# Finer-grained waits at the start, around the output projection, in the expert scatter and in the final layer norm and store of a hybrid layer kernel

A Trainium2 kernel in raw Bass, reviewed for correctness before it was run.

## The reference

~~~python
import math
import jax, jax.numpy as jnp
from jax import lax
import numpy as np
D_MODEL = 1024
BATCH = 1
SEQ = 256
DEPTH = 1
D_RNN = 1024
RNN_BLOCKS = 16
RNN_BW = D_RNN // RNN_BLOCKS
CONV_W = 4
LRU_C = 8.0
N_HEADS = 8
HEAD_DIM = 128
D_ATT = N_HEADS * HEAD_DIM
KV_RANK = 256
IDX_HEADS = 8
IDX_DIM = 64
TOPK_MAX = 256
Q_BLOCK = 128
N_BUCKETS = 32
MAX_DIST = 128
N_EXPERTS = 16
N_GROUPS = 4
EXPERTS_PER_GROUP = N_EXPERTS // N_GROUPS
TOP_K_EXPERTS = 2
D_EXPERT = 512
ALPHA = (2 * DEPTH) ** 0.25
BETA = (8 * DEPTH) ** -0.25
LN_EPS = 1e-5
RMS_EPS = 1e-6
SPLITS = (D_RNN, D_RNN, D_ATT, KV_RANK, IDX_HEADS * IDX_DIM, IDX_DIM, IDX_HEADS, D_MODEL, D_MODEL)
D_IN = sum(SPLITS)
SPLIT_AT = tuple(int(v) for v in np.cumsum(SPLITS)[:-1])
kernel_name = "hybrid_rglru_dsa_groupmoe_deepnorm"
def layer_norm(x, g, b):
    xf = x.astype(jnp.float32)
    mu = jnp.mean(xf, axis=-1, keepdims=True)
    var = jnp.mean(jnp.square(xf - mu), axis=-1, keepdims=True)
    return ((xf - mu) * lax.rsqrt(var + LN_EPS) * g + b).astype(x.dtype)
def rms_norm(x, g):
    xf = x.astype(jnp.float32)
    return (xf * lax.rsqrt(jnp.mean(jnp.square(xf), axis=-1, keepdims=True) + RMS_EPS) * g).astype(x.dtype)
def causal_depthwise_conv(x, w, b):
    S = x.shape[1]
    xp = jnp.pad(x, ((0, 0), (CONV_W - 1, 0), (0, 0)))
    return b + sum(w[k] * xp[:, k:k + S] for k in range(CONV_W))
def rg_lru(x, w_a, b_a, w_x, b_x, lam):
    B, S, _ = x.shape
    xb = x.reshape(B, S, RNN_BLOCKS, RNN_BW)
    r = jax.nn.sigmoid(jnp.einsum('bsgi,gij->bsgj', xb, w_a).reshape(B, S, D_RNN) + b_a)
    i = jax.nn.sigmoid(jnp.einsum('bsgi,gij->bsgj', xb, w_x).reshape(B, S, D_RNN) + b_x)
    log_a = (-LRU_C * r.astype(jnp.float32)) * jax.nn.softplus(-lam.astype(jnp.float32))
    a = jnp.exp(log_a)
    u = jnp.sqrt(-jnp.expm1(2.0 * log_a)) * (i * x).astype(jnp.float32)
    def combine(left, right):
        a_l, b_l = left
        a_r, b_r = right
        return a_l * a_r, a_r * b_l + b_r
    _, h = lax.associative_scan(combine, (a, u), axis=1)
    return h.astype(x.dtype)
def t5_bucket(dist):
    max_exact = N_BUCKETS // 2
    d = jnp.maximum(dist, 0)
    large = max_exact + (jnp.log(jnp.maximum(d, 1).astype(jnp.float32) / max_exact)
                         / math.log(MAX_DIST / max_exact) * (N_BUCKETS - max_exact)).astype(jnp.int32)
    large = jnp.minimum(large, N_BUCKETS - 1)
    return jnp.where(d < max_exact, d, large)
def dsa_attention(q, c_kv, q_idx, k_idx, w_idx, w_uk, w_uv, rel_bias):
    B, S = c_kv.shape[:2]
    n_keep = min(TOPK_MAX, S // 4)
    nb = S // Q_BLOCK
    q_lat = jnp.einsum('bshd,hcd->bshc', q, w_uk) * (HEAD_DIM ** -0.5)
    key_pos = jnp.arange(S, dtype=jnp.int32)
    def blocks(a):
        return jnp.swapaxes(a.reshape(B, nb, Q_BLOCK, *a.shape[2:]), 0, 1)
    def one_block(args):
        blk, ql, qi, wi = args
        t = blk * Q_BLOCK + jnp.arange(Q_BLOCK, dtype=jnp.int32)
        sc = jax.nn.relu(jnp.einsum('bqhd,bsd->bqhs', qi, k_idx))
        sc = jnp.einsum('bqhs,bqh->bqs', sc, wi).astype(jnp.float32)
        causal = key_pos[None, :] <= t[:, None]
        sc = jnp.where(causal[None], sc, -jnp.inf)
        _, idx = lax.top_k(sc, n_keep)
        valid = idx <= t[None, :, None]
        kv = jax.vmap(lambda c, ix: c[ix])(c_kv, idx)
        logits = jnp.einsum('bqhc,bqkc->bhqk', ql, kv).astype(jnp.float32)
        bias = rel_bias[t5_bucket(t[None, :, None] - idx)]
        logits = logits + jnp.moveaxis(bias, -1, 1).astype(jnp.float32)
        logits = jnp.where(valid[:, None], logits, -1e30)
        p = jax.nn.softmax(logits, axis=-1).astype(kv.dtype)
        return jnp.einsum('bhqk,bqkc->bqhc', p, kv)
    o_lat = lax.map(one_block, (jnp.arange(nb, dtype=jnp.int32), blocks(q_lat), blocks(q_idx), blocks(w_idx)))
    o_lat = jnp.swapaxes(o_lat, 0, 1).reshape(B, S, N_HEADS, KV_RANK)
    o = jnp.einsum('bshc,hcd->bshd', o_lat, w_uv)
    return o.reshape(B, S, D_ATT)
def token_mixer(x, w_in, conv_w, conv_b, lru_wa, lru_ba, lru_wx, lru_bx, lru_lambda,
                kv_norm, w_uk, w_uv, proj_rnn, proj_att, w_out, rel_bias):
    B, S, _ = x.shape
    h = x @ w_in
    x_rnn, g_rnn, q, c_kv, q_idx, k_idx, w_idx, gate_rnn, gate_att = jnp.split(h, SPLIT_AT, axis=-1)
    xr = causal_depthwise_conv(x_rnn, conv_w, conv_b)
    y_rnn = rg_lru(xr, lru_wa, lru_ba, lru_wx, lru_bx, lru_lambda) * jax.nn.gelu(g_rnn)
    y_att = dsa_attention(q.reshape(B, S, N_HEADS, HEAD_DIM), rms_norm(c_kv, kv_norm),
                          q_idx.reshape(B, S, IDX_HEADS, IDX_DIM) * (IDX_DIM ** -0.5), k_idx,
                          w_idx * (IDX_HEADS ** -0.5), w_uk, w_uv, rel_bias)
    merged = jax.nn.sigmoid(gate_rnn) * (y_rnn @ proj_rnn) + jax.nn.sigmoid(gate_att) * (y_att @ proj_att)
    return merged @ w_out
def grouped_moe(x, w_router, router_bias, w_gate, w_up, w_down):
    B, S, D = x.shape
    tok = x.reshape(B * S, D)
    aff = jax.nn.sigmoid((tok @ w_router).astype(jnp.float32))
    sel = aff + router_bias.astype(jnp.float32)
    grp = sel.reshape(-1, N_GROUPS, EXPERTS_PER_GROUP)
    grp_score = jnp.sum(lax.top_k(grp, TOP_K_EXPERTS)[0], axis=-1)
    g_best = jnp.argmax(grp_score, axis=-1)
    in_group = (jnp.arange(N_EXPERTS) // EXPERTS_PER_GROUP)[None, :] == g_best[:, None]
    _, e_idx = lax.top_k(jnp.where(in_group, sel, -jnp.inf), TOP_K_EXPERTS)
    g = jnp.take_along_axis(aff, e_idx, axis=-1)
    g = g / jnp.sum(g, axis=-1, keepdims=True)
    combine = jnp.sum(jax.nn.one_hot(e_idx, N_EXPERTS, dtype=jnp.float32) * g[..., None], axis=1)
    out = jnp.zeros_like(tok)
    for e in range(N_EXPERTS):
        he = jax.nn.silu(tok @ w_gate[e]) * (tok @ w_up[e])
        out = out + combine[:, e:e + 1].astype(tok.dtype) * (he @ w_down[e])
    return out.reshape(B, S, D)
def setup_inputs(seed: int = 0) -> dict:
    key = jax.random.key(seed)
    ks = jax.random.split(key, 24)
    f32 = jnp.float32
    L = DEPTH
    def nrm(k, shape, scale):
        return jax.random.normal(k, shape, f32) * scale
    u = jax.random.uniform(ks[9], (L, D_RNN), f32, 0.9, 0.999)
    a0 = u ** (1.0 / LRU_C)
    lru_lambda = jnp.log(a0) - jnp.log1p(-a0)
    return {
        "x": nrm(ks[0], (BATCH, SEQ, D_MODEL), 1.0),
        "w_in": nrm(ks[1], (L, D_MODEL, D_IN), D_MODEL ** -0.5),
        "conv_w": nrm(ks[2], (L, CONV_W, D_RNN), CONV_W ** -0.5),
        "conv_b": nrm(ks[3], (L, D_RNN), 0.01),
        "lru_wa": nrm(ks[4], (L, RNN_BLOCKS, RNN_BW, RNN_BW), RNN_BW ** -0.5),
        "lru_ba": nrm(ks[5], (L, D_RNN), 0.01),
        "lru_wx": nrm(ks[6], (L, RNN_BLOCKS, RNN_BW, RNN_BW), RNN_BW ** -0.5),
        "lru_bx": nrm(ks[7], (L, D_RNN), 0.01),
        "lru_lambda": lru_lambda,
        "kv_norm": 1.0 + nrm(ks[8], (L, KV_RANK), 0.02),
        "w_uk": nrm(ks[10], (L, N_HEADS, KV_RANK, HEAD_DIM), KV_RANK ** -0.5),
        "w_uv": nrm(ks[11], (L, N_HEADS, KV_RANK, HEAD_DIM), KV_RANK ** -0.5),
        "proj_rnn": nrm(ks[12], (L, D_RNN, D_MODEL), D_RNN ** -0.5),
        "proj_att": nrm(ks[13], (L, D_ATT, D_MODEL), D_ATT ** -0.5),
        "w_out": nrm(ks[14], (L, D_MODEL, D_MODEL), BETA * D_MODEL ** -0.5),
        "ln1_g": 1.0 + nrm(ks[15], (L, D_MODEL), 0.02),
        "ln1_b": nrm(ks[16], (L, D_MODEL), 0.01),
        "w_router": nrm(ks[17], (D_MODEL, N_EXPERTS), D_MODEL ** -0.5),
        "router_bias": nrm(ks[18], (N_EXPERTS,), 0.01),
        "exp_w_gate": nrm(ks[19], (L, N_EXPERTS, D_MODEL, D_EXPERT), D_MODEL ** -0.5),
        "exp_w_up": nrm(ks[20], (L, N_EXPERTS, D_MODEL, D_EXPERT), D_MODEL ** -0.5),
        "exp_w_down": nrm(ks[21], (L, N_EXPERTS, D_EXPERT, D_MODEL), BETA * D_EXPERT ** -0.5),
        "ln2_g": 1.0 + nrm(ks[22], (L, D_MODEL), 0.02),
        "ln2_b": nrm(ks[23], (L, D_MODEL), 0.01),
        "rel_bias": nrm(jax.random.fold_in(key, 99), (N_BUCKETS, N_HEADS), 0.1),
    }
def reference(x, w_in, conv_w, conv_b, lru_wa, lru_ba, lru_wx, lru_bx, lru_lambda, kv_norm,
              w_uk, w_uv, proj_rnn, proj_att, w_out, ln1_g, ln1_b, w_router, router_bias,
              exp_w_gate, exp_w_up, exp_w_down, ln2_g, ln2_b, rel_bias):
    for l in range(DEPTH):
        mix = token_mixer(x, w_in[l], conv_w[l], conv_b[l], lru_wa[l], lru_ba[l], lru_wx[l], lru_bx[l],
                          lru_lambda[l], kv_norm[l], w_uk[l], w_uv[l], proj_rnn[l], proj_att[l], w_out[l],
                          rel_bias)
        x = layer_norm(ALPHA * x + mix, ln1_g[l], ln1_b[l])
        ffn = grouped_moe(x, w_router, router_bias, exp_w_gate[l], exp_w_up[l], exp_w_down[l])
        x = layer_norm(ALPHA * x + ffn, ln2_g[l], ln2_b[l])
    return x
_drawn_inputs = setup_inputs
def setup_inputs(seed=0):
    import zlib
    import numpy as np
    out = dict(_drawn_inputs(seed))
    spreads = {}
    factors = {'conv_b': 11.475,
     'lru_ba': 192.604,
     'lru_bx': 64.0,
     'kv_norm': 8.0,
     'ln2_g': 22.71,
     'ln2_b': 46.606,
     'rel_bias': 4.384,
     'ln1_b': 3.211}
    for name, (base, spread) in spreads.items():
        noise = np.random.default_rng([zlib.crc32(name.encode()), seed]).standard_normal(out[name].shape)
        drawn = base * np.exp(spread * noise) if base else spread * noise
        out[name] = __import__('jax').numpy.asarray(drawn.astype(out[name].dtype))
    for name, factor in factors.items():
        out[name] = (out[name] * factor).astype(out[name].dtype)
    return out
~~~

## The kernel before

This version passed the check below.

Parts that the change does not touch are left out, as marked.

~~~python
from contextlib import ExitStack
import numpy as np
import concourse.bass as bass
from concourse import mybir
F32 = mybir.dt.float32
F32R = mybir.dt.float32r
I32 = mybir.dt.int32
U32 = mybir.dt.uint32
ALU = mybir.AluOpType
ACT = mybir.ActivationFunctionType
AX = mybir.AxisListType
P = 128
D = 1024
S = 256
KC = D // P
TT = S // P
HEADS = 8
HD = 128
RANK = 256
CC = RANK // P
IDX_HEADS = 8
IDX_DIM = 64
KEEP = 64
CONV = 4
LRU_C = 8.0
BUCKETS = 32
MAX_DIST = 128
EXPERTS = 16
GROUPS = 4
PER_GROUP = EXPERTS // GROUPS
FF = 512
FC = FF // P
ALPHA = 2.0 ** 0.25
LN_EPS = 1e-5
RMS_EPS = 1e-6
SLOTS = 64
PAIRS = EXPERTS // 2
ROUNDS = S // SLOTS
SUBS = 4
SUB = 1024
VEC_PARTS = ((0, 2, 3), (0, 2))
POOL_PARTS = ((1,), (1, 3))
DEPTH = 2 * SUBS
U0, G1, D0, U1, G0_NEXT, D1, U0_NEXT = 1, 2, 3, 4, 5, 6, 7
PER_PAIR = 6
# ... lines 46 to 49 left out
FILL = -3.0e38
TAKEN = -3.4e38
RING = 8
SPREAD_BANKS = (7, 2, 3, 4)
BANKS = 4
# ... lines 55 to 65 left out
PIECES = mixer_pieces()
PIECE_AT = {key: i for i, key in enumerate(PIECES)}
LOADS = [(i, min(2, len(PIECES) - i)) for i in range(0, len(PIECES), 2)]
# ... lines 69 to 77 left out
JOBS = mixer_jobs()
JOB_AT = {key: j for j, key in enumerate(JOBS)}
SCORE_HEADS = [(0, 2, 4, 6), (1, 3, 5, 7), (0, 2), (1, 3), (4, 6), (5, 7)]
EARLY = (8, 11, 14, 17)
BY_DVE = {"ckv", "q", "v", "pr", "pa"}
def emptied_count(j):
    mine = JOBS[j][0] in BY_DVE
    return mine, sum((k in BY_DVE) == mine for k, _ in JOBS[:j + 1])
# ... lines 86 to 89 left out
def hybrid_layer(nc, x, xT, wp, w_widx, conv_w, conv_b, lru_w, lru_ba, lru_bx, lam, kvn, ln1_g, ln1_b,
                 w_router, router_bias, w_gate, w_up, w_down, ln2_g, ln2_b, rel_bias, bucket_hot, out):
    with ExitStack() as ctx:
        def sb(name, shape, dt=F32):
            return ctx.enter_context(nc.sbuf_tensor(name, shape, dt))
        def next_address():
            return -(-nc.sbuf_base // 32) * 32
        def sem(name):
            return ctx.enter_context(nc.semaphore(name))
        scratch = nc.dram_tensor("bias_scratch", [HEADS, 3 * P], F32, kind="Internal").ap()
        NPAGE = 10
# ... lines 101 to 191 left out
        hst = sb("hst", [P, 2, 8])
        stats = sb("stats", [P, TT, 2, 6])
        mv = sb("mv", [P, TT, 4])
        rt = sb("rt", [P, TT, 96])
        cnt = sb("cnt", [P, 4])
        cnt_i = sb("cnt_i", [P, 4], I32)
        tmpm = lg[:, 0, 0:S]
        ps = [ctx.enter_context(nc.psum_tensor(f"ps{i}", [P, 512], F32)) for i in range(8)]
        s_small = sem("small_loaded")
        s_xT = sem("xT_loaded")
        s_lruw = sem("lruw_loaded")
        s_lruz = sem("lruw_zeroed")
        s_ring = [sem(f"ring_loaded{i}") for i in range(RING // 2)]
        s_x = sem("x_loaded")
        s_bvec = sem("bias_vector")
        s_bput = sem("bias_stored")
        s_toep = sem("toeplitz_loaded")
        s_tfp = sem("toeplitz_in_psum")
        s_tf = sem("toeplitz_ready")
        s_ln1 = sem("ln1_vectors")
        s_ln2 = sem("ln2_vectors")
        s_const = sem("constants")
        s_job = sem("job_done")
        s_actE = sem("emptied_by_act")
        s_dveE = sem("emptied_by_dve")
        s_sq = sem("ckv_squares")
        s_ms = sem("ckv_mean_squares")
# ... lines 219 to 275 left out
        s_ye = sem("y_half_copied")
        s_ys = sem("y_ready")
        s_gp = sem("spread_in_psum")
        s_g = sem("spread_ready")
        s_sp4 = sem("spread_out_in_psum")
        s_start = sem("accumulator_started")
        s_ac = sem("accumulated")
        s_fin = sem("result_ready")
        s_out = sem("result_stored")
        s_v = sem("vector_chain")
        s_a = sem("scalar_chain")
        s_p = sem("pool_chain")
        SMALL = 14
        block = ctx.enter_context(nc.Block())
        def piece(i):
            return ring[:, i % RING, :]
        def expert_ap(u, p, e):
            src = (w_gate, w_up, w_down)[u]
            return src[bass.ds(p * 2 + e, 1), :, :].rearrange("o p a -> (o p) a")
        @block.sync
        def _(sp_e):
            sp_e.dma_start(xT_sb, xT).then_inc(s_xT, 16)
            def ring_load(n):
                i, m = LOADS[n]
                if i >= RING:
                    sp_e.wait_ge(s_job, jobs_to_free(i + m - 1 - RING))
                sp_e.dma_start(ring[:, i % RING:i % RING + m, :],
                               wp[i:i + m, :, :].rearrange("a p b -> p a b")).then_inc(s_ring[n % 4], 16)
            ring_load(0)
            for dst, src in ((widx_w[:, :, :], w_widx), (cw, conv_w), (cb, conv_b), (ba, lru_ba), (bx, lru_bx),
                             (lam_sb, lam), (kvn_sb, kvn), (router_w[:, :, :], w_router), (relb[:, :], rel_bias),
                             (bhot, bucket_hot), (rb_sb[:, :], router_bias.partition_broadcast(P))):
                sp_e.dma_start(dst, src).then_inc(s_small, 16)
            for n in (1, 2, 3):
                ring_load(n)
            sp_e.wait_ge(s_lruz, 1)
            for par in range(2):
                for m in range(2):
                    sp_e.dma_start(lruw[64 * par:64 * par + 64, :, m, 64 * par:64 * par + 64],
                                   lru_w[par, m].rearrange("i c j -> i c j")).then_inc(s_lruw, 16)
            for n in range(4, len(LOADS)):
                ring_load(n)
                if n == 6:
                    sp_e.wait_ge(s_bvec, 1)
# ... lines 320 to 323 left out
                if LOADS[n][0] <= PIECE_AT[("gr", 2)] < LOADS[n][0] + 2:
                    sp_e.wait_ge(s_conv, KC)
                    sp_e.wait_ge(s_bput, 16)
                    sp_e.dma_start(toep_rev, bass.AP(tensor=scratch.tensor, offset=scratch.offset,
                                                     ap=[[1, P], [3 * P, HEADS], [1, S]])).then_inc(s_toep, 16)
                if LOADS[n][0] <= PIECE_AT[("wo", 0)] < LOADS[n][0] + 2:
                    sp_e.wait_ge(s_job, JOB_AT[("q", HEADS - 1)] + 1)
                    sp_e.dma_start(x_sb, x.rearrange("(t p) d -> p t d", p=P)).then_inc(s_x, 16)
                    sp_e.wait_ge(s_bm, HEADS)
                    sp_e.dma_start(lnv[:, 0, :], ln1_g.partition_broadcast(P)).then_inc(s_ln1, 16)
                    sp_e.dma_start(lnv[:, 1, :], ln1_b.partition_broadcast(P)).then_inc(s_ln1, 16)
            sp_e.wait_ge(s_dveE, emptied_count(JOB_AT[("pa", KC - 1)])[1])
            sp_e.dma_start(ew[1][1][:, :], expert_ap(1, 0, 1)).then_inc(s_wl[1][1], 16)
            sp_e.wait_ge(s_wo, 2 * TT)
            sp_e.dma_start(ew[1][2][:, :], expert_ap(2, 0, 1)).then_inc(s_wl[1][2], 16)
            sp_e.dma_start(ln2v[:, 0, :], ln2_g.partition_broadcast(P)).then_inc(s_ln2, 16)
            sp_e.dma_start(ln2v[:, 1, :], ln2_b.partition_broadcast(P)).then_inc(s_ln2, 16)
            def load_pair(n, p, g0, d1=D1):
                for e, u, place in ((0, 0, g0), (0, 1, U0), (1, 0, G1), (0, 2, D0), (1, 1, U1), (1, 2, d1)):
                    sp_e.wait_ge(s_sub, n * (SUBS * PER_PAIR) + (SUBS * (place + 1) + DEPTH))
                    sp_e.dma_start(ew[e][u][:, :], expert_ap(u, p, e)).then_inc(s_wl[e][u], 16)
            def load_round(b):
                load_pair(PAIRS * b, 1, 0)
                with sp_e.Fori(1, PAIRS - 1) as p:
                    load_pair(p + PAIRS * b, p + 1, -1)
            load_round(0)
            sp_e.wait_ge(s_cnt, 1)
            def further(b):
                with sp_e.If(sp_e.value_load(cnt_i[0:1, b:b + 1], min_val=0, max_val=1)):
                    load_pair(PAIRS * b - 1, 0, -1, D1 - 1)
                    load_round(b)
                    if b + 1 < ROUNDS:
                        further(b + 1)
            further(1)
            sp_e.wait_ge(s_fin, 1)
            sp_e.dma_start(out[0:P, :], acc[:, 0, :]).then_inc(s_out, 16)
            sp_e.wait_ge(s_fin, 2)
            sp_e.dma_start(out[P:S, :], acc[:, 1, :]).then_inc(s_out, 16)
            sp_e.wait_ge(s_out, 32)
        @block.gpsimd
        def _(pool):
            pool.memset(page(T_), 0.0).then_inc(s_lruz, 1)
            pool.memset(ident[:, :], 0.0).then_inc(s_p, 1)
            pool.memset(flip[:, :], 0.0).then_inc(s_p, 1)
            pool.memset(before[:, :], 1.0).then_inc(s_p, 1)
            pool.memset(causal[:, :], 0.0).then_inc(s_p, 1)
            pool.memset(ones[:, :], 1.0).then_inc(s_const, 1)
            pool.wait_ge(s_p, 4)
            pool.affine_select(out=flip[:, :], in_=flip[:, :], compare_op=ALU.not_equal, fill=1.0, base=1 - P,
                               pattern=[[1, P]], channel_multiplier=1).then_inc(s_const, 1)
            pool.affine_select(out=ident[:, :], in_=ident[:, :], compare_op=ALU.not_equal, fill=1.0, base=0,
# ... lines 375 to 388 left out
            def low(n, e, u, place):
                for r in POOL_PARTS[u == 2]:
                    pool.wait_ge(s_hi, n * (SUBS * PER_PAIR) + (SUBS * place + r + 1))
                    pool.tensor_tensor(lo[e][u][:, r * SUB:(r + 1) * SUB], ew[e][u][:, r * SUB:(r + 1) * SUB],
                                       whi[:, place % 2 * SUBS + r, :].bitcast(F32), ALU.subtract).then_inc(s_lop, 1)
            def pair(n, last=False):
                low(n, 0, 1, U0)
                low(n, 1, 0, G1)
                low(n, 0, 2, D0)
                low(n, 1, 1, U1)
                if not last:
                    low(n, 0, 0, G0_NEXT)
                low(n, 1, 2, D1 - 1 if last else D1)
            def all_pairs(b):
                low(PAIRS * b, 0, 0, 0)
# ... lines 404 to 416 left out
        def _(act):
# ... lines 418 to 485 left out
            for h in range(HEADS + 1):
# ... lines 487 to 493 left out
                if h >= 1:
# ... lines 495 to 499 left out
                    act.activation(oT[:, h - 1, :], ps[7][:, 0:S], ACT.Copy).then_inc(s_o, 1)
            def high(n, e, u, place, parts=range(SUBS)):
                act.wait_ge(s_wl[e][u], (n + 1 if place in (G0_NEXT, U0_NEXT) and e == 0 and u < 2 else n) * 16 + 16)
                for r in parts:
                    act.wait_ge(s_sub, n * (SUBS * PER_PAIR) + (SUBS * place + r + 1))
# ... lines 505 to 513 left out
            def gate_half(n, e, place):
                product_done(n, place)
                m = n + 1 if place == G0_NEXT else n
                act.wait_ge(s_he, m * 2 + (e + 1))
                act.activation(gsb, ps[0][SLOTS:P, :], ACT.Copy).then_inc(s_fg, 1)
# ... lines 519 to 535 left out
            def pair(n, par, first=False, last=False):
                if not first:
                    y_half(n - 1, 1, D1)
                silu(n, 0)
                high(n, 1, 0, G1)
                up_half(n, 0, U0)
                high(n, 0, 2, D0)
                gate_half(n, 1, G1)
                high(n, 1, 1, U1, (0, 1))
                hidden_T(n, 0)
                if not last:
                    gathered(n + 1, 0, 1 - par)
                    gathered(n + 1, 1, 1 - par)
                high(n, 1, 1, U1, (2, 3))
                silu(n, 1)
                y_half(n, 0, D0)
                if last:
                    high(n, 1, 2, D1 - 1)
                    up_half(n, 1, U1)
                else:
                    high(n, 0, 0, G0_NEXT)
                    up_half(n, 1, U1)
                    high(n, 1, 2, D1)
                hidden_T(n, 1)
                if last:
                    y_half(n, 1, D1 - 1)
                else:
                    gate_half(n, 0, G0_NEXT)
                    high(n, 0, 1, U0_NEXT)
            def all_pairs(b):
                n = PAIRS * b
                if b:
                    high(n, 0, 0, 0)
                    high(n, 0, 1, U0)
                gathered(n, 0, 0)
                gathered(n, 1, 0)
                gate_half(n, 0, 0)
                pair(n, 0, first=True)
                with act.Fori(1, PAIRS - 1, 2) as p:
                    pair(p + n, 1)
                    pair(p + (n + 1), 0)
                pair(n + PAIRS - 1, 1, last=True)
            def deviation(t):
                act.wait_ge(s_var, t + 1)
# ... lines 580 to 587 left out
            act.wait_ge(s_wo, 2 * TT)
            high(0, 0, 0, 0, (0, 1))
            deviation(1)
            high(0, 0, 0, 0, (2, 3))
            x1_T(1)
            for t in range(TT):
                act.wait_ge(s_rl, t + 1)
                act.activation(rt[:, t, 0:EXPERTS], ps[6 + t][:, 0:EXPERTS], ACT.Sigmoid).then_inc(s_aff, 1)
            high(0, 0, 1, U0)
            act.activation(stat[:, 8:9], ones[:, 0:1], ACT.Silu)
            for t in range(TT):
                act.activation(acc[:, t, :], x1[:, t, :], ACT.Copy, scale=ALPHA).then_inc(s_start, 1)
            all_pairs(0)
            def further(b):
                with act.If(act.value_load(cnt_i[0:1, b:b + 1], min_val=0, max_val=1)):
                    all_pairs(b)
                    if b + 1 < ROUNDS:
                        further(b + 1)
            further(1)
            for t in range(TT):
                act.wait_ge(s_var, TT + t + 1)
                act.activation(mv[:, t, 2:3], mv[:, t, 2:3], ACT.Sqrt).then_inc(s_std, 1)
        @block.tensor
        def _(pe):
            def need(kind, c):
                i = PIECE_AT[(kind, c)]
                n = i // 2
                pe.wait_ge(s_ring[n % 4], 16 * (n // 4 + 1))
                return piece(i)
            def start_job(kind, c):
                j = JOB_AT[(kind, c)]
                if j >= BANKS:
                    by_dve, n = emptied_count(j - BANKS)
                    pe.wait_ge(s_dveE if by_dve else s_actE, n)
                return ps[j % BANKS]
            for free, count in ((s_htp, 1), (s_sp4, 1), (s_sub, DEPTH)):
                pe.sem_inc(free, count)
            def stay_awake(bank, count):
                for i in range(count):
                    pe.matmul(ps[bank][:, 0:P], ident[:, :], ident[:, :], start=(i == 0), stop=(i == count - 1))
            pe.wait_ge(s_const, 6)
            stay_awake(7, 9)
            pe.wait_ge(s_xT, 16)
            for c in range(CC):
                w = need("ckv", c).rearrange("p (k n) -> p k n", k=KC)
                for t in range(TT):
                    for k in range(KC):
# ... lines 635 to 637 left out
            for t in range(TT):
# ... lines 639 to 641 left out
                ins.then_inc(s_job, 1)
            def plain(kind, c, rhs, wait=None):
                w = need(kind, c)
                o = start_job(kind, c)
                if wait:
# ... lines 647 to 712 left out
            def logits(h):
                pe.wait_ge(s_dveE, emptied_count(JOB_AT[("q", h)])[1])
                pe.wait_ge(s_actE, emptied_count(JOB_AT[("k", h)])[1])
                if h >= 2:
                    pe.wait_ge(s_lm, h - 1)
# ... lines 718 to 735 left out
                if h < HEADS:
                    logits(h)
                if h + 2 < HEADS:
                    plain("q", h + 2, xT_sb)
                if h >= 1:
                    probs_T(h - 1)
                if h < HEADS:
                    plain("pr", h, gel, (s_y, 1))
                if h >= 1:
                    values(h - 1)
            for c in range(KC):
                plain("pa", c, oT, (s_o, HEADS))
            last = emptied_count(JOB_AT[("pa", KC - 1)])[1]
            pe.wait_ge(s_dveE, last)
            for k in range(0, KC, 1):
                need("wo", k)
            for t in range(TT):
                for f in range(2):
                    for k in range(KC):
                        ins = pe.matmul(ps[2 * t + f][:, :], merged[:, k, t * P:(t + 1) * P],
                                        piece(PIECE_AT[("wo", k)])[:, f * 512:(f + 1) * 512],
                                        start=(k == 0), stop=(k == KC - 1))
                    ins.then_inc(s_wo, 1)
            for t in range(TT):
                pe.wait_ge(s_x1, t + 1)
                for k in range(2):
                    if t >= 1:
                        pe.wait_ge(s_x1T, 2 * t - 1 + k)
                    for i in range(4):
                        ins = pe.transpose(ps[4 + k][:, i * P:(i + 1) * P],
                                           x1[:, t, (4 * k + i) * P:(4 * k + i + 1) * P], ident[:, :])
                    ins.then_inc(s_x1Tp, 1)
                for k in range(KC):
# ... lines 769 to 780 left out
            def gather(k):
                for i in range(4):
                    for t in range(TT):
                        ins = pe.matmul(ps[3 + k][:, i * P:(i + 1) * P],
                                        x1[:, t, (4 * k + i) * P:(4 * k + i + 1) * P], hot[:, t, :],
                                        start=(t == 0), stop=(t == TT - 1))
                ins.then_inc(s_xgp, 1)
# ... lines 788 to 800 left out
            def hidden(n, e, u, place, par):
                m = n + 1 if place == G0_NEXT else n
                pe.wait_ge(s_xgl, m * 2 + 3)
                pe.wait_ge(s_us if u else s_gs, m * 2 + (e + 1))
                for r in parts(n, u, place):
                    for k in (2 * r, 2 * r + 1):
# ... lines 807 to 821 left out
            def down(n, e, place):
                pe.wait_ge(s_htl, n * 2 + (e + 2))
                pe.wait_ge(s_ys, n * 4 + (2 * e + 1))
                for r in parts(n, 2, place):
                    for f in range(2):
                        hi_r = whi[:, place % 2 * SUBS + r, f * 512:(f + 1) * 512]
                        lo_r = lo[e][2][:, r * D + f * 512:r * D + (f + 1) * 512]
                        stat = heS[:, r, :, :].rearrange("p a b -> p (a b)")
                        pe.matmul(ps[5 + f][:, :], stat, hi_r, start=(r == 0), stop=False)
                        ins = pe.matmul(ps[5 + f][:, :], stat, lo_r, start=False, stop=(r == FC - 1))
                    ins.then_inc(s_sub, 1)
            def spread_T(n):
                pe.wait_ge(s_hotc, n + 1)
                pe.wait_ge(s_ac, n * 4 + 1)
                for t in range(TT):
                    ins = pe.transpose(ps[7][:, t * P:(t + 1) * P], hotc[:, t, :], ident[:, :])
                ins.then_inc(s_gp, 1)
            def spread_out(n, gathers):
                pe.wait_ge(s_g, n + 1)
                pe.wait_ge(s_ys, n * 4 + 5)
                pe.wait_ge(s_htl, n * 2 + 3)
                pe.wait_ge(s_xgl, n * 2 + (2 * gathers + 1))
                for i, bank in enumerate(SPREAD_BANKS):
                    t, f = i // 2, i % 2
                    pe.matmul(ps[bank][:, :], spread[:, t, :], ysb[:, f * 512:(f + 1) * 512], start=True,
                              stop=True).then_inc(s_sp4, 1)
            def pair(n, par, first=False, last=False):
                hidden(n, 0, 1, U0, par)
                if not first:
                    spread_out(n - 1, 2)
                hidden(n, 1, 0, G1, par)
                if not last:
                    gather_next(n, 0)
                hidden_T(n, 0)
                if not last:
                    gather_next(n, 1)
                down(n, 0, D0)
                hidden(n, 1, 1, U1, par)
                if not last:
                    hidden(n, 0, 0, G0_NEXT, 1 - par)
                hidden_T(n, 1)
                spread_T(n)
                down(n, 1, D1 - 1 if last else D1)
                if last:
                    spread_out(n, 1)
            def all_pairs(b):
# ... lines 868 to 874 left out
                with pe.Fori(1, PAIRS - 1, 2) as p:
                    pair(p + n, 1)
                    pair(p + (n + 1), 0)
                pair(n + PAIRS - 1, 1, last=True)
            all_pairs(0)
            def further(b):
# ... lines 881 to 886 left out
        def _(dve):
# ... lines 888 to 912 left out
            link(dve.tensor_scalar(sp[:, 6, :], sp[:, 5, :], LRU_C, None, ALU.mult))
            dve.tensor_scalar(sp[:, 7, :], sp[:, 5, :], -LRU_C, None, ALU.mult).then_inc(s_sp, 1)
            for t in range(TT):
                dve.wait_ge(s_sq, t + 1)
# ... lines 917 to 920 left out
            for t in range(TT):
                b = job("ckv", t)
                dve.tensor_scalar(ckv[:, t, :], b[:, 0:RANK], stat[:, 6 + t:7 + t], None, ALU.mult).then_inc(s_ckv, 1)
                dve.tensor_scalar(wid[:, t, :], b[:, RANK:RANK + IDX_HEADS], IDX_HEADS ** -0.5, None,
                                  ALU.mult).then_inc(s_dveE, 1)
            dve.wait_ge(s_dveE, 2)
            dve.wait_ge(s_const, 6)
            for g in range(6):
# ... lines 929 to 951 left out
            def convolve(c):
                dve.wait_ge(s_actE, emptied_count(JOB_AT[("xr", c)])[1])
                for k in (2, 1, 0):
                    ins = dve.scalar_tensor_tensor(conv[:, c, :], xrnn[:, c, k:k + S], cw[:, k, c:c + 1], conv[:, c, :],
# ... lines 956 to 962 left out
            for c in range(CC):
                dve.tensor_scalar(ckvT[:, c, :], ps[7][:, c * S:(c + 1) * S], kvn_sb[:, c:c + 1], None,
                                  ALU.mult).then_inc(s_ckvT, 1)
            dve.wait_ge(s_actE, emptied_count(JOB_AT[("lru", KC - 1)])[1])
            dve.wait_ge(s_conv, KC)
            dve.tensor_tensor(page(I_), page(I_), page(B_), ALU.mult).then_inc(s_conv, 1)
# ... lines 969 to 982 left out
            for i in range(4):
                dve.tensor_copy(v_sb[:, i // 2, (i % 2) * 512:(i % 2) * 512 + 512], job("v", i)[:, :]).then_inc(s_dveE, 1)
            def q_out(h):
                dve.tensor_scalar(q_sb[:, h, :], job("q", h)[:, 0:S], HD ** -0.5, None, ALU.mult).then_inc(s_dveE, 1)
            q_out(0)
            q_out(1)
            for h in range(HEADS):
# ... lines 990 to 994 left out
                o = ps[4 + b]
                link(dve.tensor_tensor_reduce(lg[:, b, 0:P], o[:, 0:P], bm[:, b, 0:P], 1.0, -3.0e38, ALU.add, ALU.max,
                                              hst[:, b, 0:1]))
                ins = dve.tensor_tensor_reduce(lg[:, b, P:3 * P], o[:, P:3 * P], bm[:, b, P:3 * P], 1.0, -3.0e38,
                                               ALU.add, ALU.max, hst[:, b, 1:2])
                ins.then_inc(s_bmu, 1)
                dve.wait_ge(s_bmu, h + 1)
                dve.tensor_scalar(hst[:, b, 2:4], hst[:, b, 0:2], -1.0, None, ALU.mult).then_inc(s_lm, 1)
                if h + 2 < HEADS:
                    q_out(h + 2)
                dve.wait_ge(s_exp, 2 * h + 2)
                link(dve.reciprocal(hst[:, b, 6:8], hst[:, b, 4:6]))
                link(dve.tensor_scalar(lg[:, b, 0:P], lg[:, b, 0:P], hst[:, b, 6:7], None, ALU.mult))
                dve.tensor_scalar(lg[:, b, P:3 * P], lg[:, b, P:3 * P], hst[:, b, 7:8], None, ALU.mult).then_inc(s_pn, 1)
                dve.tensor_tensor(merged[:, h, :], job("pr", h)[:, 0:S], sig_r[:, h, :], ALU.mult).then_inc(s_dveE, 1)
            for c in range(KC):
                link(dve.tensor_tensor(tmpm, job("pa", c)[:, 0:S], sig_a[:, c, :], ALU.mult))
                dve.tensor_tensor(merged[:, c, :], merged[:, c, :], tmpm, ALU.add).then_inc(s_dveE, 1)
                dve.wait_ge(s_dveE, emptied_count(JOB_AT[("pa", c)])[1])
            def norm(t, zt, gv, bv, count, made=None):
                for f in range(2):
                    if made:
                        made(f)
                    link(dve.bn_stats(stats[:, t, f, :], zt[:, f * 512:(f + 1) * 512]))
                link(dve.bn_aggr(mv[:, t, 0:2], stats[:, t, :, :].rearrange("p a b -> p (a b)")))
                dve.tensor_scalar(mv[:, t, 2:3], mv[:, t, 1:2], LN_EPS, None, ALU.add).then_inc(s_var, 1)
                link(dve.scalar_tensor_tensor(zt, zt, mv[:, t, 0:1], gv, ALU.subtract, ALU.mult))
                dve.wait_ge(s_std, count)
                link(dve.reciprocal(mv[:, t, 3:4], mv[:, t, 2:3]))
                return dve.scalar_tensor_tensor(zt, zt, mv[:, t, 3:4], bv, ALU.mult, ALU.add)
            big = -3.0e38
            def both(make):
                for t in range(TT):
                    make(t).then_inc(s_v, 1)
                chain[0] += TT
                dve.wait_ge(s_v, chain[0])
            def route():
                aff, sel, cho, gat = (rt[:, :, 16 * i:16 * i + 16] for i in range(4))
                dve.wait_ge(s_aff, TT)
                link(dve.tensor_tensor(sel, aff, rb_sb[:, :].unsqueeze(1).to_broadcast([P, TT, EXPERTS]), ALU.add))
                t8, i8, gs, a4 = rt[:, :, 64:72], rt[:, :, 72:80], rt[:, :, 80:88], rt[:, :, 88:92]
                s4 = sel.rearrange("p t (g e) -> p t g e", e=PER_GROUP)
                hi = t8.rearrange("p t (g e) -> p t g e", e=2)
                lo_ = i8.rearrange("p t (g e) -> p t g e", e=2)
                link(dve.tensor_tensor(hi, s4[:, :, :, 0:2], s4[:, :, :, 2:4], ALU.max))
                link(dve.tensor_tensor(lo_, s4[:, :, :, 0:2], s4[:, :, :, 2:4], ALU.min))
                link(dve.memset(gs, big))
                b4, c4 = gat[:, :, 0:4], gat[:, :, 4:8]
                link(dve.tensor_tensor(a4, hi[:, :, :, 0], hi[:, :, :, 1], ALU.max))
                link(dve.tensor_tensor(b4, hi[:, :, :, 0], hi[:, :, :, 1], ALU.min))
                link(dve.tensor_tensor(c4, lo_[:, :, :, 0], lo_[:, :, :, 1], ALU.max))
                link(dve.tensor_tensor(b4, b4, c4, ALU.max))
                link(dve.tensor_tensor(gs[:, :, 0:4], a4, b4, ALU.add))
                both(lambda t: dve.max(t8[:, t, :], gs[:, t, :]))
                both(lambda t: dve.max_index(i8[:, t, :].bitcast(U32), t8[:, t, :], gs[:, t, :]))
                link(dve.tensor_copy(a4[:, :, 0:1], i8[:, :, 0:1].bitcast(U32)))
                both(lambda t: dve.tensor_scalar(gat[:, t, 0:4], slot_no[:, 0:4], a4[:, t, 0:1], big, ALU.not_equal, ALU.mult))
                both(lambda t: dve.tensor_tensor(
                    cho[:, t, :].rearrange("p (g e) -> p g e", e=PER_GROUP), s4[:, t],
                    gat[:, t, 0:4].unsqueeze(2).to_broadcast([P, GROUPS, PER_GROUP]), ALU.add))
                both(lambda t: dve.max(t8[:, t, :], cho[:, t, :]))
                both(lambda t: dve.max_index(i8[:, t, :].bitcast(U32), t8[:, t, :], cho[:, t, :]))
                link(dve.tensor_copy(a4[:, :, 0:2], i8[:, :, 0:2].bitcast(U32)))
                both(lambda t: dve.tensor_scalar(gat[:, t, :], slot_no[:, 0:16], a4[:, t, 0:1], None, ALU.is_equal))
                both(lambda t: dve.scalar_tensor_tensor(cho[:, t, :], slot_no[:, 0:16], a4[:, t, 1:2], gat[:, t, :],
                                                        ALU.is_equal, ALU.add))
# ... lines 1061 to 1063 left out
                for t in range(TT):
                    dve.tensor_scalar(gat[:, t, :], gat[:, t, :], a4[:, t, 3:4], None, ALU.mult).then_inc(s_msk, 1)
            def low(n, e, u, place, parts=range(SUBS)):
                for r in VEC_PARTS[u == 2]:
                    if r not in parts:
                        continue
                    dve.wait_ge(s_hi, n * (SUBS * PER_PAIR) + (SUBS * place + r + 1))
                    dve.tensor_tensor(lo[e][u][:, r * SUB:(r + 1) * SUB], ew[e][u][:, r * SUB:(r + 1) * SUB],
                                      whi[:, place % 2 * SUBS + r, :].bitcast(F32), ALU.subtract).then_inc(s_lo, 1)
            dve.wait_ge(s_x, 16)
            dve.wait_ge(s_ln1, 32)
            for t in range(TT):
                def residual(f):
                    dve.wait_ge(s_wo, 2 * t + f + 1)
                    link(dve.scalar_tensor_tensor(x1[:, t, f * 512:(f + 1) * 512], x_sb[:, t, f * 512:(f + 1) * 512], ALPHA,
                                                  ps[2 * t + f][:, :], ALU.mult, ALU.add))
                norm(t, x1[:, t, :], lnv[:, 0, :], lnv[:, 1, :], t + 1, residual).then_inc(s_x1, 1)
            low(0, 0, 0, 0)
            route()
            dve.wait_ge(s_pos, 1)
            dve.wait_ge(s_msk, TT)
            link(dve.scalar_tensor_tensor(rt[:, :, 64:80], ps[2][:, 0:32].rearrange("p (t e) -> p t e", t=TT), 1.0,
                                          rt[:, :, 32:48], ALU.add, ALU.mult))
            link(dve.tensor_scalar(rt[:, :, 64:80], rt[:, :, 64:80], -1.0, None, ALU.add))
            def one_hots(p, b):
                src = slot_no[:, SLOTS * b:SLOTS * (b + 1)].unsqueeze(1).to_broadcast([P, 2, SLOTS])
                for t in range(TT):
                    ins = dve.tensor_tensor(hot[:, t, :].rearrange("p (e s) -> p e s", e=2), src,
                                            rt[:, t, bass.ds(p * 2 + 64, 2)].unsqueeze(2).to_broadcast([P, 2, SLOTS]),
# ... lines 1093 to 1104 left out
            dve.wait_ge(s_pos, 2)
            link(dve.tensor_reduce(cnt[:, 0:1], ps[5][:, 0:16], AX.X, ALU.max))
            for b in range(1, ROUNDS):
                link(dve.tensor_scalar(cnt[:, b:b + 1], cnt[:, 0:1], float(SLOTS * b), None, ALU.is_gt))
            dve.tensor_copy(cnt_i[:, :], cnt[:, :]).then_inc(s_cnt, 1)
            def gathered(n, k, par):
# ... lines 1111 to 1130 left out
            def y_sum(n, e):
                for f in range(2):
                    dve.wait_ge(s_ye, n * 4 + (2 * e + f + 1))
                    y = ysb[64 * e:64 * e + 64, f * 512:(f + 1) * 512]
                    dve.tensor_tensor(y, ps[5 + f][64 * e:64 * e + 64, :], y, ALU.add).then_inc(s_ys, 1)
            def accumulate(n):
                dve.wait_ge(s_ac, n * 4 + 1)
                for i, bank in enumerate(SPREAD_BANKS):
# ... lines 1139 to 1141 left out
                    dve.tensor_tensor(a, ps[bank][:, :], a, ALU.add).then_inc(s_ac, 1)
            def pair(n, par, pn, b, first=False, last=False):
                if not first:
                    y_sum(n - 1, 1)
# ... lines 1146 to 1174 left out
                dve.tensor_copy(spread, ps[7][:, 0:S].rearrange("p (a b) -> p a b", a=TT)).then_inc(s_g, 1)
                if not last:
                    dve.wait_ge(s_hot, n + 2)
                    gate_hots(pn)
                if last:
                    y_sum(n, 1)
                    accumulate(n)
                    dve.wait_ge(s_ac, n * 4 + 5)
                else:
                    low(n, 0, 1, U0_NEXT)
            def all_pairs(b):
# ... lines 1186 to 1199 left out
                with dve.Fori(1, PAIRS - 1, 2) as p:
                    pair(p + n, 1, p + 1, b)
                    pair(p + (n + 1), 0, p + 2, b)
                pair(n + PAIRS - 1, 1, None, b, last=True)
            dve.wait_ge(s_start, TT)
            all_pairs(0)
            dve.wait_ge(s_cnt, 1)
            def further(b):
                with dve.If(dve.value_load(cnt_i[0:1, b:b + 1], min_val=0, max_val=1)):
                    all_pairs(b)
                    if b + 1 < ROUNDS:
                        further(b + 1)
            further(1)
            dve.wait_ge(s_ln2, 32)
            for t in range(TT):
                norm(t, acc[:, t, :], ln2v[:, 0, :], ln2v[:, 1, :], TT + t + 1).then_inc(s_fin, 1)
def laid_out(a):
    a = {k: np.ascontiguousarray(v) for k, v in a.items()}
    x, w_in = a["x"][0], a["w_in"][0]
    sizes = (1024, 1024, HEADS * HD, RANK, IDX_HEADS * IDX_DIM, IDX_DIM, IDX_HEADS, D, D)
    w_xr, w_g, w_q, w_ckv, w_qi, w_ki, w_wi, w_gr, w_ga = np.split(w_in, np.cumsum(sizes)[:-1], axis=1)
    def cols(w, c):
        return w[:, c * P:(c + 1) * P].reshape(KC, P, P).transpose(1, 0, 2).reshape(P, 1024)
    by_kind = {"ckv": w_ckv, "qidx": w_qi, "xr": w_xr, "g": w_g, "gr": w_gr, "ga": w_ga, "q": w_q,
               "pr": a["proj_rnn"][0], "pa": a["proj_att"][0], "kidx": np.concatenate([w_ki, w_ki], axis=1)}
    uk, uv = a["w_uk"][0], a["w_uv"][0]
    pieces = []
    for kind, c in PIECES:
        if kind == "uk":
            w = uk[4 * c:4 * c + 4].reshape(4, CC, P, HD).transpose(2, 0, 1, 3).reshape(P, 1024)
        elif kind == "uv":
            w = uv[:, c * P:(c + 1) * P, :].transpose(1, 0, 2).reshape(P, 1024)
        elif kind == "wo":
            w = a["w_out"][0][c * P:(c + 1) * P, :]
        else:
            w = cols(by_kind[kind], c)
        pieces.append(w)
# ... lines 1237 to 1244 left out
    g = {
        "x": x, "xT": x.T.reshape(KC, P, S).transpose(1, 0, 2), "wp": np.stack(pieces),
        "w_widx": w_wi.reshape(KC, P, IDX_HEADS).transpose(1, 0, 2),
        "conv_w": a["conv_w"][0].reshape(CONV, KC, P).transpose(2, 0, 1), "conv_b": features(a["conv_b"][0]),
# ... lines 1249 to 1259 left out
def kernel(**inputs):
# ... lines 1261 to 1264 left out
    args = [nc.dram_tensor(n, v.shape, mybir.dt.from_np(v.dtype), kind="ExternalInput").ap() for n, v in arrays.items()]
    args.append(nc.dram_tensor("out", [S, D], F32, kind="ExternalOutput").ap())
# ... lines 1267 to 1270 left out
~~~

## The change

The change shortens stalls at several phase boundaries. The first weight piece gets its own load and semaphore so that the first matmuls can start sooner, and the output projection starts on each `merged` chunk as it becomes ready instead of waiting for all of them. The scatter of expert outputs starts when the first half of `ysb` is summed, and the last pair's up-projection evacuation moves ahead of the final weight split. The final layer norm shifts and stores its result in 512-column halves so that output DMAs overlap the remaining vector work.

~~~diff
--- before.py
+++ after.py
@@ -200,8 +200,9 @@
         s_small = sem("small_loaded")
         s_xT = sem("xT_loaded")
         s_lruw = sem("lruw_loaded")
         s_lruz = sem("lruw_zeroed")
+        s_first = sem("first_piece_loaded")
         s_ring = [sem(f"ring_loaded{i}") for i in range(RING // 2)]
         s_x = sem("x_loaded")
         s_bvec = sem("bias_vector")
         s_bput = sem("bias_stored")
@@ -300,9 +301,10 @@
                 if i >= RING:
                     sp_e.wait_ge(s_job, jobs_to_free(i + m - 1 - RING))
                 sp_e.dma_start(ring[:, i % RING:i % RING + m, :],
                                wp[i:i + m, :, :].rearrange("a p b -> p a b")).then_inc(s_ring[n % 4], 16)
-            ring_load(0)
+            sp_e.dma_start(ring[:, 0, :], wp[0, :, :]).then_inc(s_first, 16)
+            sp_e.dma_start(ring[:, 1, :], wp[1, :, :]).then_inc(s_ring[0], 16)
             for dst, src in ((widx_w[:, :, :], w_widx), (cw, conv_w), (cb, conv_b), (ba, lru_ba), (bx, lru_bx),
                              (lam_sb, lam), (kvn_sb, kvn), (router_w[:, :, :], w_router), (relb[:, :], rel_bias),
                              (bhot, bucket_hot), (rb_sb[:, :], router_bias.partition_broadcast(P))):
                 sp_e.dma_start(dst, src).then_inc(s_small, 16)
@@ -354,13 +356,14 @@
                     load_round(b)
                     if b + 1 < ROUNDS:
                         further(b + 1)
             further(1)
-            sp_e.wait_ge(s_fin, 1)
-            sp_e.dma_start(out[0:P, :], acc[:, 0, :]).then_inc(s_out, 16)
-            sp_e.wait_ge(s_fin, 2)
-            sp_e.dma_start(out[P:S, :], acc[:, 1, :]).then_inc(s_out, 16)
-            sp_e.wait_ge(s_out, 32)
+            for t in range(TT):
+                for f in range(2):
+                    sp_e.wait_ge(s_fin, 2 * t + f + 1)
+                    half = slice(f * 512, (f + 1) * 512)
+                    sp_e.dma_start(out[t * P:(t + 1) * P, half], acc[:, t, half]).then_inc(s_out, 16)
+            sp_e.wait_ge(s_out, 2 * TT * 16)
         @block.gpsimd
         def _(pool):
             pool.memset(page(T_), 0.0).then_inc(s_lruz, 1)
             pool.memset(ident[:, :], 0.0).then_inc(s_p, 1)
@@ -549,10 +552,11 @@
                 high(n, 1, 1, U1, (2, 3))
                 silu(n, 1)
                 y_half(n, 0, D0)
                 if last:
-                    high(n, 1, 2, D1 - 1)
+                    high(n, 1, 2, D1 - 1, (0, 1, 2))
                     up_half(n, 1, U1)
+                    high(n, 1, 2, D1 - 1, (3,))
                 else:
                     high(n, 0, 0, G0_NEXT)
                     up_half(n, 1, U1)
                     high(n, 1, 2, D1)
@@ -611,9 +615,12 @@
         def _(pe):
             def need(kind, c):
                 i = PIECE_AT[(kind, c)]
                 n = i // 2
-                pe.wait_ge(s_ring[n % 4], 16 * (n // 4 + 1))
+                if i == 0:
+                    pe.wait_ge(s_first, 16)
+                else:
+                    pe.wait_ge(s_ring[n % 4], 16 * (n // 4 + 1))
                 return piece(i)
             def start_job(kind, c):
                 j = JOB_AT[(kind, c)]
                 if j >= BANKS:
@@ -744,15 +751,16 @@
                 if h >= 1:
                     values(h - 1)
             for c in range(KC):
                 plain("pa", c, oT, (s_o, HEADS))
-            last = emptied_count(JOB_AT[("pa", KC - 1)])[1]
-            pe.wait_ge(s_dveE, last)
-            for k in range(0, KC, 1):
-                need("wo", k)
+            in_first = max(c for c in range(KC) if JOB_AT[("pa", c)] % BANKS == 0)
+            pe.wait_ge(s_dveE, emptied_count(JOB_AT[("pa", in_first)])[1])
             for t in range(TT):
                 for f in range(2):
                     for k in range(KC):
+                        if t == 0 and f == 0:
+                            need("wo", k)
+                            pe.wait_ge(s_dveE, emptied_count(JOB_AT[("pa", k)])[1])
                         ins = pe.matmul(ps[2 * t + f][:, :], merged[:, k, t * P:(t + 1) * P],
                                         piece(PIECE_AT[("wo", k)])[:, f * 512:(f + 1) * 512],
                                         start=(k == 0), stop=(k == KC - 1))
                     ins.then_inc(s_wo, 1)
@@ -837,13 +845,14 @@
                     ins = pe.transpose(ps[7][:, t * P:(t + 1) * P], hotc[:, t, :], ident[:, :])
                 ins.then_inc(s_gp, 1)
             def spread_out(n, gathers):
                 pe.wait_ge(s_g, n + 1)
-                pe.wait_ge(s_ys, n * 4 + 5)
                 pe.wait_ge(s_htl, n * 2 + 3)
                 pe.wait_ge(s_xgl, n * 2 + (2 * gathers + 1))
                 for i, bank in enumerate(SPREAD_BANKS):
                     t, f = i // 2, i % 2
+                    if t == 0:
+                        pe.wait_ge(s_ys, n * 4 + (4 + f))
                     pe.matmul(ps[bank][:, :], spread[:, t, :], ysb[:, f * 512:(f + 1) * 512], start=True,
                               stop=True).then_inc(s_sp4, 1)
             def pair(n, par, first=False, last=False):
                 hidden(n, 0, 1, U0, par)
@@ -1010,9 +1019,9 @@
             for c in range(KC):
                 link(dve.tensor_tensor(tmpm, job("pa", c)[:, 0:S], sig_a[:, c, :], ALU.mult))
                 dve.tensor_tensor(merged[:, c, :], merged[:, c, :], tmpm, ALU.add).then_inc(s_dveE, 1)
                 dve.wait_ge(s_dveE, emptied_count(JOB_AT[("pa", c)])[1])
-            def norm(t, zt, gv, bv, count, made=None):
+            def norm(t, zt, gv, count, made=None):
                 for f in range(2):
                     if made:
                         made(f)
                     link(dve.bn_stats(stats[:, t, f, :], zt[:, f * 512:(f + 1) * 512]))
@@ -1020,8 +1029,9 @@
                 dve.tensor_scalar(mv[:, t, 2:3], mv[:, t, 1:2], LN_EPS, None, ALU.add).then_inc(s_var, 1)
                 link(dve.scalar_tensor_tensor(zt, zt, mv[:, t, 0:1], gv, ALU.subtract, ALU.mult))
                 dve.wait_ge(s_std, count)
                 link(dve.reciprocal(mv[:, t, 3:4], mv[:, t, 2:3]))
+            def scale_shift(t, zt, bv):
                 return dve.scalar_tensor_tensor(zt, zt, mv[:, t, 3:4], bv, ALU.mult, ALU.add)
             big = -3.0e38
             def both(make):
                 for t in range(TT):
@@ -1076,9 +1086,10 @@
                 def residual(f):
                     dve.wait_ge(s_wo, 2 * t + f + 1)
                     link(dve.scalar_tensor_tensor(x1[:, t, f * 512:(f + 1) * 512], x_sb[:, t, f * 512:(f + 1) * 512], ALPHA,
                                                   ps[2 * t + f][:, :], ALU.mult, ALU.add))
-                norm(t, x1[:, t, :], lnv[:, 0, :], lnv[:, 1, :], t + 1, residual).then_inc(s_x1, 1)
+                norm(t, x1[:, t, :], lnv[:, 0, :], t + 1, residual)
+                scale_shift(t, x1[:, t, :], lnv[:, 1, :]).then_inc(s_x1, 1)
             low(0, 0, 0, 0)
             route()
             dve.wait_ge(s_pos, 1)
             dve.wait_ge(s_msk, TT)
@@ -1211,9 +1222,12 @@
                         further(b + 1)
             further(1)
             dve.wait_ge(s_ln2, 32)
             for t in range(TT):
-                norm(t, acc[:, t, :], ln2v[:, 0, :], ln2v[:, 1, :], TT + t + 1).then_inc(s_fin, 1)
+                norm(t, acc[:, t, :], ln2v[:, 0, :], TT + t + 1)
+                for f in range(2):
+                    half = slice(f * 512, (f + 1) * 512)
+                    scale_shift(t, acc[:, t, half], ln2v[:, 1, half]).then_inc(s_fin, 1)
 def laid_out(a):
     a = {k: np.ascontiguousarray(v) for k, v in a.items()}
     x, w_in = a["x"][0], a["w_in"][0]
     sizes = (1024, 1024, HEADS * HD, RANK, IDX_HEADS * IDX_DIM, IDX_DIM, IDX_HEADS, D, D)
~~~

## The check

The check is the build for the chip, then a run in the instruction-level simulator with its race detector on. The run must end, and the outputs must be finite and agree with the reference within bounds. The ways it can end:

A. it passes
B. a data race: two accesses to the same memory (SBUF, PSUM or DRAM) that nothing orders, a PSUM bank conflict among them
C. a semaphore race: a wait that different increments can meet, or an increment or clear that is not ordered with a wait and can change what the wait sees
D. deadlock or hang: instructions wait on each other for ever, whether the build finds the cycle, the simulator stops, or the run times out
E. NaN or inf turns up in an output or on the way
F. wrong values: finite, but they differ from the reference by more than the check allows
G. a read of memory that was never written or still holds another tile's data, or an access out of bounds
H. the build refuses the kernel: no space, an operand or instruction that the hardware rules do not allow, or a check of the builder such as low-precision accumulation
I. the chip stops the program with an error

## The review, before the run

**Output projection (least trusted).** PE formerly waited for every `pa` job to be emptied. It now waits for the last `pa` job in bank 0, then, inside the `t == 0 and f == 0` group, for `need("wo", k)` and the emptied count of `pa` k.
- Bank 0: eight consecutive `pa` jobs over `BANKS = 4` put two in `ps[0]`. `in_first` is the later one, and the jobs after it use banks 1 to 3. The DVE increment on `s_dveE` sits on the `merged` add. That add follows the linked read of `job("pa", c)`, so the bank has been read by then.
- By the Trainium skill's PSUM page, a start flag clears bits only in the bank it writes, so DVE reads of banks 1 to 3 are unaffected.
- `merged[:, k, :]`: the same increment publishes it. DVE then writes only later chunks.
- `ps[1]` to `ps[3]` are first written after the k = 7 wait, which is the old full wait.
- Ring pieces: every `wo` piece is waited for in the first group, before any later group reuses it. PE has issued all `pa` jobs by then, so SP's `s_job` waits can be met and no cycle forms.

**First piece.** Piece 0 signals `s_first` and piece 1 signals `s_ring[0]`. `need` sends `i == 0` to `s_first`, and piece 1 still waits for `s_ring[0]` at 16. Load 4 reuses slots 0 and 1 and brings `s_ring[0]` to 32, which matches `16 * (n // 4 + 1)` for n = 4. It first waits on `s_job` for the jobs that consumed piece 1. The ckv jobs read each piece after its own wait. Both destinations are [128, 1024], as the sources are.

**Scatter.** `down(0, 0)` waits for `s_ys` at 1 before any `y_sum`, so the counter starts one ahead.
- After `y_sum(n, 0)` it is 4n+3. After the two halves of `y_sum(n, 1)` it is 4n+4 and 4n+5.
- Waiting for `n * 4 + (4 + f)` before half f therefore covers both expert rows of that half.
- The t = 1 matmuls follow both waits.
- Bank 7 is still guarded by `s_g`, and the other scatter banks keep the `s_htl` and `s_xgl` waits.
- The early matmul reads columns 0 to 511 while DVE writes columns 512 to 1023 and reads bank 6. These are disjoint.
- `s_sp4` increments keep their count and order.

**Last pair on ACT.** `high(n, 1, 2, D1 - 1)` is split into (0, 1, 2), then `up_half`, then (3,).
- `D1 - 1` is 5, and r = 3 waits for `s_sub` at 24n+24. With the eight starting credits that means D0 is finished, so whi slot 7 is free.
- No other `high` comes between the parts, so `s_hi` keeps its order.
- For u == 2 DVE handles r = 0 and 2, and Pool handles 1 and 3, so DVE never waits on the delayed part.
- Pool reaches r = 3 only after its U1 parts, so PE can finish U1, release `up_half`, and let ACT produce r = 3. There is no cycle. The same holds in the conditional rounds.

**Final norm and store.** `norm` ends with a linked reciprocal, and the earlier in-place multiply is linked too, so `scale_shift` reads finished data. The visible calls match the new signature. LN1 still increments `s_x1` once per t. LN2 increments `s_fin` four times, and SP waits for `2 * t + f + 1`, which is 1 to 4. The four stores cover all rows and columns, and the last wait is 2·2·16 = 64. A store of one half overlaps no DVE write to that half.

**Other.** Arithmetic and accumulation order are unchanged, and no operand is new in kind. One extra semaphore and one extra wait expression in a PE loop are small costs. The remaining doubt lies in the parts left out, chiefly the DVE pair body and the job order.

A 93%, B 2%, C 1%, D 2%, E 0.3%, F 0.7%, G 0.3%, H 0.5%, I 0.2%

Forecast: A.

## The result

The version passed the check.

## An earlier try

An earlier version of this change failed with a data race:

~~~text
PsumBankConflict: PSUM bank conflict (core 0): PE WRITE(ps0) and the earlier DVE READ(ps0) both use PSUM bank 0, partitions 0-31, and nothing orders them: the earlier instruction is DVE instruction #218 and engine PE is only synchronized with DVE instructions through #217. Two engines may not access one 2048-byte PSUM bank within the same 32-partition quadrant at the same time, reads included and whether or not their bytes overlap (here partitions 0-127 on DVE and 0-127 on PE): the bank is one single-ported RAM per partition and the hardware does not arbitrate. On trn2 the NEFF runs to completion and NRT reports TRAINIUM_NC_ERROR_TYPE_PSUM_COLLISION (NRT_EXEC_COMPLETED_WITH_ERR, code 1004), a colliding read can return corrupted data and a colliding Activation or DVE write is mostly dropped; measured for every pairing of a PE write, an Activation read or write and a DVE read or write in one block, clean across quadrants and across banks. Order the two with a semaphore wait, or put them on different banks. (neuron-cc's scheduler fences such pairs, in a pass concourse does not run; Tile serializes the accesses to each PSUM bank.)
[cut]
~~~

From that version to this one:

~~~diff
--- before.py
+++ after.py
@@ -746,19 +746,20 @@
                     plain("q", h + 2, xT_sb)
                 if h >= 1:
                     probs_T(h - 1)
                 if h < HEADS:
                     plain("pr", h, gel, (s_y, 1))
                 if h >= 1:
                     values(h - 1)
             for c in range(KC):
                 plain("pa", c, oT, (s_o, HEADS))
-            pe.wait_ge(s_dveE, emptied_count(JOB_AT[("pa", BANKS)])[1])
+            in_first = max(c for c in range(KC) if JOB_AT[("pa", c)] % BANKS == 0)
+            pe.wait_ge(s_dveE, emptied_count(JOB_AT[("pa", in_first)])[1])
             for t in range(TT):
                 for f in range(2):
                     for k in range(KC):
                         if t == 0 and f == 0:
                             need("wo", k)
                             pe.wait_ge(s_dveE, emptied_count(JOB_AT[("pa", k)])[1])
                         ins = pe.matmul(ps[2 * t + f][:, :], merged[:, k, t * P:(t + 1) * P],
                                         piece(PIECE_AT[("wo", k)])[:, f * 512:(f + 1) * 512],
                                         start=(k == 0), stop=(k == KC - 1))
~~~

## Which parts matter

Each of these was run through the same check:

- the change without its part at lines 358 to 555 (from `sp_e.wait_ge(s_fin, 1)`) of the kernel before: failed with a data race ("RaceCondition: Single-core race (core 0) / READ(pages) without proper synchronization with prior op WRITE(pages) which is DVE instruction #616, but this READ is only synchronized with DVE instructions through #615. The current op is SDMA packets on HWDGE queue of SP (qSPDynamicHW) engines 0,1,2,3,4,5,6,7,8,9,10,11,12,13,14,15 (#110 on engine 0). / Prior Instruction I-10695 : DVE TensorScalarPtr out=[dt.float32@pages_set+2560:[[20480, 128], [1, 512]]] in=[dt.float32@pages_set+2560:[[20480, 128], [1, 512]], dt.float32@mv_set+3:[[8, 128], [1, 1]], dt.float3")
- the change without its part at lines 615 to 751 (from `pe.wait_ge(s_ring[n % 4], 16 * (n // 4 + 1))`) of the kernel before: passed the check

## Why

**Bank 0 before the output projection.** This is where an earlier try broke. PE now issues the first projection matmul into `ps[0]` while DVE may still be reading `pa` results out of other banks.
- The order on bank 0 comes from `in_first = max(c for c in range(KC) if JOB_AT[("pa", c)] % BANKS == 0)` and the wait on `s_dveE` that follows it.
- DVE increments `s_dveE` on the `merged` add, which comes after the linked read of `job("pa", c)`. The last `pa` read of `ps[0]` is therefore over when PE starts.

The earlier try waited for `JOB_AT[("pa", BANKS)]`, that is for chunk 4. The bank comes from the job number, `ps[j % BANKS]`, not from the chunk number.
- The tool reported PE's write of `ps0` against a DVE read at instruction #218, with PE synchronized only through #217.
- So the last `pa` job in bank 0 is later than chunk 4. If the reported write is the first matmul, the adjacent numbers point at chunk 5, but the message names no matmul.
- The only difference shown between that try and the passing version is the choice of chunk, so this pair decides the point.

**`merged` and the other banks.** Before each k of the first group PE waits for `emptied_count(JOB_AT[("pa", k)])[1]`, so chunk k is written before it is read. `ps[1]` to `ps[3]` are first written after the k = 7 wait, which equals the old full wait. Testing `t == 0` alone would be redundant; waiting for a smaller k would race. Neither was run.

**Final store.** LN2 now increments `s_fin` four times, and SP waits for `2 * t + f + 1`, which runs from 1 to 4.
- The run without the part at lines 358 to 555 kept `sp_e.wait_ge(s_fin, 1)` before a full-width store. It raced with DVE #616, synchronized through #615.
- That write covers 512 columns at element 2560. With 20480 elements over ten pages, a page is 2048, so an `acc` starting at page 1 has columns 512 to 1023 of tile 0 there.
- The two ends of this semaphore must change together. The same run also put back the old order of `high`, so it says nothing about that move alone.

**First piece.** Piece 0 raises `s_first` and piece 1 raises `s_ring[0]` to 16. Load 4 brings `s_ring[0]` to 32, as `16 * (n // 4 + 1)` asks. Had both first loads raised `s_ring[0]`, the wait for load 4 would have been met too early (not run).

The run without the part at lines 615 to 751 passed, with PE waiting on `s_ring[0]` for piece 0 as well.
- In that run only piece 1's load raised `s_ring[0]` to the 16 that this wait asks for.
- The Trainium skill's page "DMA: Bandwidth & Descriptors" says that each engine's increment lands after every earlier write from that engine. It also says that a 128-partition tile uses all 16 engines. Under that rule piece 1's full count covers piece 0, which fits the pass.
- So `s_first` lets PE start before piece 1 has landed. In the changed version it is what orders the first read of piece 0; in that run the wait on `s_ring[0]` stood in for it. The same run also restored the full `merged` wait, which is stricter.

**Scatter.** `y_sum(n, 1)` raises `s_ys` from 4n+3 to 4n+4 and 4n+5, and PE waits for `n * 4 + (4 + f)` before half f. The t = 1 matmuls follow both waits. With `3 + f`, half 0 could start before expert 1's rows were summed (not run).

**Last pair on ACT.** The part (3,) needs `s_sub` at 24n + 24, no other `high` lies between, and Pool takes U1 before D1 − 1. `all_pairs(0)` runs this path, and the check ended.

**Not settled.** No run isolates the scatter wait or the `high` split. The pass alone does not show whether the rounds behind `further(1)` were entered.

## On a chip

The pass shows that the accesses are ordered in the simulator's model; no run on a chip is shown, and nothing shows whether the finer waits save time. By the skill page "PSUM — Partial Sum Buffer" a bank conflict on the chip ends with status 1004 and can corrupt reads, so the `in_first` wait matters there just as much.

## The review in hindsight

The forecast was right. The deciding step was on bank 0: "`in_first` is the later one, and the jobs after it use banks 1 to 3", followed by the remark that the increment on the `merged` add comes after the read of `job("pa", c)`. That is the ordering which the earlier try lacked, and the review ranked the place as least trusted.

It took the `pa` jobs to be consecutive, but the conclusion does not need this: the `max` over `% BANKS == 0` picks the last `pa` job in bank 0 as long as the job numbers rise with the chunk.

The count of `s_fin` from 1 to 4 against four stores is also borne out, since the run with the old SP waits raced. The review took `s_first` and `s_ring[0]` one by one, which is sound. It did not remark that piece 1's count alone sufficed in the check, as the run without the PE part shows. That costs nothing for the verdict.

## What to carry to other kernels

When a full wait is relaxed so that the next phase reuses one PSUM bank early, find the last reader of that bank, on each engine that reads it, by the same index the allocation uses, and check that the new wait covers it. Here a chunk number in place of a job number modulo the bank count gave a bank conflict. When one increment is split into several, recount every waiter: an old count of 1 then covers only the first part, as the store race showed.
